# A change to a kernel

A Trainium2 kernel in raw Bass. Each change is traced through the code before it is run; then its result is given, and at the end why.

## The inputs

From the reference program:

~~~python
D_MODEL = 1024
BATCH = 1
SEQ = 256
DEPTH = 2
N_HEADS = 8
N_KV_HEADS = 2
HEAD_DIM = 64
Q_PER_KV = N_HEADS // N_KV_HEADS
ATTN_WIDTH = N_HEADS * HEAD_DIM
KV_WIDTH = N_KV_HEADS * HEAD_DIM
N_BRANCH = 3
CMP_LEN = 32
CMP_STRIDE = 16
CMP_HIDDEN = 128
SEL_LEN = 64
SEL_TOPK = 16
N_LOCAL_SEL = 2
WINDOW = 512
Q_BLOCK = 64
CONV_WIDTH = D_MODEL // 2
CONV_KERNEL = 31
MIX_WIDTH = ATTN_WIDTH + CONV_WIDTH
IN_WIDTH = ATTN_WIDTH + 6 * KV_WIDTH + N_HEADS * N_BRANCH + 2 * CONV_WIDTH
ROPE_THETA = 500000.0
ROPE_DIM = HEAD_DIM // 4
D_FF = 7 * D_MODEL // 2
N_EXPERTS = 8
TOP_K = 2
MOE_BLOCK = 128
EPS = 1e-6
MEM_LEN = 256
MLA_HEADS = 6
MLA_NOPE = 64
MLA_ROPE = 32
MLA_V = 64
MLA_Q_RANK = 256
MLA_KV_RANK = 128
ROPE_THETA_2 = 10000.0
DIFF_HEADS = 6
DIFF_HD = 32
MOBA_HEADS = 4
MOBA_HD = 64
MOBA_BLOCK = 256
MOBA_TOPK = 3
MOBA_Q_CHUNK = 32
Q_BLOCK_2 = 128
CROSS_HEADS = 4
CROSS_HD = D_MODEL // CROSS_HEADS
D_FF_2 = 4 * D_MODEL
NEG = -1e30
N_ALIBI = DIFF_HEADS + MOBA_HEADS
def setup_inputs(seed=0):
    out = dict(first_inputs(seed))
    for name, value in second_inputs(seed + 1).items():
        if name != "x":
            out[name + "_2"] = value
    return out
def setup_inputs(seed=0):
    import zlib
    import numpy as np
    out = dict(_drawn_inputs(seed))
    spreads = {}
    factors = {'q_norm_g': 4.873,
     'k_norm_g': 3.84,
     'cmp_pos_k': 6.464,
     'attn_norm_2': 4.487,
     'mla_q_norm_2': 8.0,
     'mla_kv_norm_2': 8.0,
     'diff_lambda_q1_2': 5.278,
     'diff_lambda_k1_2': 8.0,
     'diff_sub_norm_2': 7.083,
     'cross_norm_2': 8.0,
     'mem_norm_2': 8.0,
     'mlp_norm_2': 2.89,
     'final_norm_2': 2.845}
    for name, (base, spread) in spreads.items():
        noise = np.random.default_rng([zlib.crc32(name.encode()), seed]).standard_normal(out[name].shape)
        drawn = base * np.exp(spread * noise) if base else spread * noise
        out[name] = jnp.asarray(drawn.astype(out[name].dtype))
    for name, factor in factors.items():
        out[name] = (out[name] * factor).astype(out[name].dtype)
    return out
~~~

## The kernel

This version passes the check below. Parts that the changes do not touch are left out, as marked.

~~~python
from contextlib import ExitStack
import numpy as np
import concourse.bass as bass
from concourse import mybir
F32 = mybir.dt.float32
F32R = mybir.dt.float32r
I32 = mybir.dt.int32
U32 = mybir.dt.uint32
ALU = mybir.AluOpType
ACT = mybir.ActivationFunctionType
AX = mybir.AxisListType.X
P = 128
S = 256
T = S // P
D = 1024
KC = D // P
# ... lines 17 to 20 left out
HEADS, KV_HEADS, HD = 8, 2, 64
QPK = HEADS // KV_HEADS
CMP_LEN, CMP_STRIDE, CMP_HID = 32, 16, 128
NCMP = (S - CMP_LEN) // CMP_STRIDE + 1
CONV_CH, TAPS = 512, 31
CC = CONV_CH // P
# ... lines 27 to 33 left out
MLA_H, NOPE, MROPE, MLA_V, QR, KVR = 6, 64, 32, 64, 256, 128
DIFF_H, DIFF_D = 6, 32
MOBA_H = 4
CROSS_H, CROSS_D = 4, 256
CKV0, KR0, DQ0, DK0, DV0, MQ0, MK0, MV0 = 256, 384, 416, 800, 1184, 1568, 1824, 2080
# ... lines 39 to 45 left out
HALF = KC // 2
# ... lines 47 to 52 left out
B1W = 4 * HD
B2W = HD + 4 * DIFF_D
# ... lines 55 to 61 stand in the diff
        def sb(name, shape, dt=F32):
            return ctx.enter_context(nc.sbuf_tensor(name, shape, dt))
        def sem(name):
            return ctx.enter_context(nc.semaphore(name))
        PS = ctx.enter_context(nc.psum_tensor("PS", [P, 8, BANK], F32))
# ... lines 67 to 69 left out
        X = sb("X", [P, T, D])
        H = sb("H", [P, T, D])
        HTh = sb("HTh", [P, KC, S], F32R)
        latent_at = nc.sbuf_base
        HTl = sb("HTl", [P, KC, S], F32R)
        lat = nc.alloc_sbuf_tensor_at("lat", [P, KC * S], F32, offset=latent_at)
        proj = sb("proj", [P, T, IN2])
# ... lines 77 to 82 left out
        ident = sb("ident", [P, P])
        ones = sb("ones", [P, P])
        mean_w = sb("mean_w", [P, P])
        before = sb("before", [P, P])
        slot_no = sb("slot_no", [P, P])
        causal = sb("causal", [P, S])
        cmask = sb("cmask", [P, T, 16])
        cvalid = sb("cvalid", [P, T])
        dist = sb("dist", [P, T, S])
# ... lines 92 to 96 left out
        posi = sb("posi", [P, 8], I32)
        posf = sb("posf", [P, 8])
        rowi = sb("rowi", [P, S], I32)
        inv = sb("inv", [P, 24])
        ang = sb("ang", [P, 56])
# ... lines 102 to 107 stand in the diff
        mx = sb("mx", [P, 2, 4])
        nb = sb("nb", [P, 2, 4])
# ... lines 110 to 112 left out
        hid = sb("hid", [P, 2, 30])
# ... lines 114 to 122 left out
        QT = scr[:, 0:24 * S].rearrange("p (m s) -> p m s", s=S)
        CT = scr[:, 4096:4096 + CC * (S + TAPS - 1)].rearrange("p (c s) -> p c s", c=CC)
        Y = scr[:, 5248:5248 + CC * S].rearrange("p (c s) -> p c s", c=CC)
# ... lines 126 to 128 left out
        QM = lat[:, 0:T * MLA_H * 96].rearrange("p (t h d) -> p t h d", t=T, h=MLA_H)
        CQT = lat[:, 1152:1152 + 3 * S].rearrange("p (k s) -> p k s", s=S)
        KVH = scr[:, 19 * S:19 * S + T * MLA_H * P].rearrange("p (t n) -> p t n", t=T)
        MEM = scr[:, 0:T * D].rearrange("p (t d) -> p t d", t=T)
# ... lines 133 to 155 left out
        lin_out = sem("lin_out")
        turned = sem("turned")
        turn_out = sem("turn_out")
        pow_in = sem("pow_in")
        pow_out = sem("pow_out")
        norm_rows = sem("norm_rows")
        norm_tr = sem("norm_tr")
        norm_hi = sem("norm_hi")
        norm_T = sem("norm_T")
# ... lines 165 to 170 left out
        o_full = sem("o_full")
# ... lines 172 to 175 left out
        hid_tr = sem("hid_tr")
# ... lines 177 to 182 stand in the diff
        ln_sq = sem("ln_sq")
# ... lines 184 to 188 left out
        trig_in = sem("trig_in")
        trig_ok = sem("trig_ok")
        mem_ld = sem("mem_ld")
        fin_ld = sem("fin_ld")
        x_done = sem("x_done")
# ... lines 194 to 220 left out
        out_st = sem("out_st")
        def col1(layer, name, n=1, off=0):
            c = layer * C1W + C1[name] + off
            return cols[:, c:c + n]
        def col2(layer, name, n=1, off=0):
            c = 2 * C1W + layer * C2W + C2[name] + off
            return cols[:, c:c + n]
        router_w = cols[:, 2 * (C1W + C2W):].rearrange("p (k e) -> p k e", e=EXPERTS)
        def raw_slot(r, k, n, rows=P):
# ... lines 230 to 234 left out
        def unit(t, kl, scores, bias, scale, values, dv, end, kbs=None):
            return dict(t=t, kl=kl, scores=scores, bias=bias, scale=scale, values=values, dv=dv,
                        end=end, kbs=kbs or [P] * (kl // P))
        def tok(t):
            return slice(t * P, t * P + P)
# ... lines 240 to 261 left out
        def mla_units():
            out_ = []
            for h0, n in ((0, 4), (4, 2)):
                for t in range(T):
                    kl = (t + 1) * P
                    hs = range(h0, h0 + n)
                    sc = [[(QT[0:NOPE, h, tok(t)], QT[0:NOPE, 12 + h, 0:kl]),
                           (QT[0:MROPE, 6 + h, tok(t)], QT[0:MROPE, 18, 0:kl])] for h in hs]
                    val = [[KVH[:, kb, h * P + NOPE:h * P + P] for kb in range(t + 1)] for h in hs]
                    out_.append(unit(t, kl, sc, ("shared", causal[:, S - kl:]), 96 ** -0.5, val, MLA_V,
                                     ("plain", h0 * MLA_V)))
            return out_
        def diff_units():
            out_ = []
            for g in range(3):
                for t in range(T):
                    kl = (t + 1) * P
                    ms = range(4 * g, 4 * g + 4)
                    sc = [[(QT[0:DIFF_D, m, tok(t)], QT[0:DIFF_D, 12 + m, 0:kl])] for m in ms]
                    val = [[proj[:, kb, DV0 + (m // 2) * 64:DV0 + (m // 2) * 64 + 64]
                            for kb in range(t + 1)] for m in ms]
                    scale = DIFF_D ** -0.5
                    bias = ("slopes", dist[:, t, 0:kl], [-SLOPES[m // 2] / scale for m in ms])
                    out_.append(unit(t, kl, sc, bias, scale, val, 64, ("diff", 384 + g * 128)))
            return out_
        def moba_units():
            out_ = []
            for t in range(T):
                kl = (t + 1) * P
                sc = [[(QT[0:64, m, tok(t)], QT[0:64, 4 + m, 0:kl])] for m in range(MOBA_H)]
                val = [[proj[:, kb, MV0 + m * 64:MV0 + m * 64 + 64] for kb in range(t + 1)]
                       for m in range(MOBA_H)]
                scale = 64 ** -0.5
                bias = ("slopes", dist[:, t, 0:kl], [-SLOPES[DIFF_H + m] / scale for m in range(MOBA_H)])
                out_.append(unit(t, kl, sc, bias, scale, val, 64, ("plain", 768)))
            return out_
# ... lines 298 to 307 left out
        def heads_batch(src, base, width, n_heads, dst0, dst=None):
# ... lines 309 to 330 left out
        for src, base, width, step, n, dst0 in ((QMf, 0, NOPE, 96, 6, 0), (QMf, NOPE, MROPE, 96, 6, 6),
                                                (KVH, 0, NOPE, P, 6, 12), (proj, KR0, MROPE, 0, 1, 18)):
# ... lines 333 to 336 left out
        t_diff = heads_batch(proj, DQ0, DIFF_D, 12, 0) + heads_batch(proj, DK0, DIFF_D, 12, 12)
        t_moba = heads_batch(proj, MQ0, 64, 4, 0) + heads_batch(proj, MK0, 64, 4, 4)
# ... lines 339 to 402 left out
        def _(sp):
# ... lines 404 to 492 left out
            sp.wait_ge(e_lo, done)
            freed = range(base - RING, base)
            for layer in range(LAYERS):
# ... lines 496 to 499 left out
                plain(rows_of(a["mla_w_ukv_2"][layer], 0, 1, 0, 768), 1, 768, 4 * T)
# ... lines 501 to 519 stand in the diff
            def power(*widths):
                for n in widths:
                    c.pow += 1
                    pool.wait_ge(pow_in, c.pow)
                    pool.tensor_tensor(rs[:, 0:n], st[:, 0:n], mhalf[:].to_broadcast([P, n]),
                                       ALU.pow).then_inc(pow_out, 1)
# ... lines 526 to 558 left out
        def _(pe):
# ... lines 560 to 574 left out
            def lin_bank():
                if c.lin >= 4:
                    pe.wait_ge(lin_out, c.lin - 3)
                c.lin += 1
                return 4 + (c.lin - 1) % 4
            def linear(n):
                banks = [lin_bank() for _ in range(T)]
# ... lines 582 to 587 stand in the diff
                                         (slice(None), i), kc == 0, kc == KC - 1)
# ... lines 589 to 601 left out
            def turn(batches):
                for srcs, dst, gain in batches:
                    if c.turn >= 4:
                        pe.wait_ge(turn_out, c.turn - 3)
                    off = 0
                    for s in srcs:
                        rows, width = s.shape[0], s.shape[1]
                        mm = pe.transpose(PS[0:width, c.turn % 4, off:off + rows], s, ident[0:rows, 0:rows])
# ... lines 610 to 625 stand in the diff
            def attention(units):
                pe.wait_ge(lin_out, c.lin)
                pe.wait_ge(turn_out, c.turn)
# ... lines 629 to 673 left out
                pe.wait_ge(o_out, c.unit)
            def ffn(chunks, gated):
                parts = 2 if gated else 1
                def hidden(j):
                    for g in range(parts):
                        for half in range(2):
# ... lines 680 to 685 stand in the diff
                                    kc = half * HALF + i
                                    mm = product(PS[:, bank, :], HTh[:, kc, tok(t)], HTl[:, kc, tok(t)], w,
# ... lines 688 to 699 left out
                def down(j):
                    for half in range(2):
                        w = split_slot(piece(), 2, D)
                        for t in range(T):
                            if half == 0:
                                pe.wait_ge(hid_T, c.hid + 2 * j + t + 1)
                            for i in range(2):
                                k = 2 * half + i
                                for n in range(2):
# ... lines 709 to 714 stand in the diff
                        hidden(j)
# ... lines 716 to 719 left out
                c.hid += 2 * chunks
# ... lines 721 to 726 stand in the diff
                            mm = pe.matmul(PS[:, bank, t * 8:t * 8 + 8], h[:, kc, tok(t)].bitcast(F32),
                                           router_w[:, kc, :], start=(kc == 0 and n == 0),
# ... lines 729 to 738 left out
                base = c.piece
# ... lines 740 to 816 left out
                pe.wait_ge(e_acc, steps * 4 + 4)
# ... lines 818 to 824 stand in the diff
                turn(t_conv)
                for c0, n in IN1_BLOCKS[3:]:
                    linear(n)
                pe.wait_ge(lin_out, c.lin)
# ... lines 829 to 867 left out
                pe.wait_ge(turn_out, c.turn)
# ... lines 869 to 905 stand in the diff
                turn(t_cross)
                attention(cross_units())
                turn(t_mix2)
# ... lines 909 to 915 stand in the diff
            c = Count()
            past_moe = [False]
            def ahead():
                limit = len(raw_of) if past_moe[0] else before_moe
                while c.split < min(c.piece + AHEAD, limit):
                    i = c.split
                    r = raw_of[i]
                    act.wait_ge(w_ld[r % RING], 16 * (r // RING + 1))
                    if i >= SPLITS and not before_moe <= i < before_moe + SPLITS:
                        act.wait_ge(*pe_done[i - SPLITS])
                    n = size_of[i]
                    act.activation(Wh[:, i % SPLITS, 0:n], ring[:, r % RING, 0:n], ACT.Copy).then_inc(w_hi, 1)
                    c.split += 1
# ... lines 929 to 939 stand in the diff
            def turn_mix(batches):
                for srcs, dst, gain in batches:
                    act.wait_ge(turned, c.turn + 1)
                    act.activation(dst, PS[:, c.turn % 4, :].rearrange("p (m s) -> p m s", m=2),
                                   ACT.Copy).then_inc(mix_hi, 1)
                    c.turn += 1
            def take(dst, func=ACT.Copy, n=None, rows=P, more=None):
# ... lines 947 to 949 left out
                width = n or dst.shape[-1]
# ... lines 951 to 955 left out
            def turn(batches):
                for srcs, dst, gain in batches:
                    act.wait_ge(turned, c.turn + 1)
                    width = srcs[0].shape[1]
                    n = sum(s.shape[0] for s in srcs)
                    src = PS[0:width, c.turn % 4, 0:n].rearrange("p (m s) -> p m s", m=dst.shape[1])
                    if gain is None:
                        act.activation(dst, src, ACT.Copy).then_inc(turn_out, 1)
                    else:
                        act.activation(dst, src, ACT.Copy, scale=gain).then_inc(turn_out, 1)
                    c.turn += 1
# ... lines 967 to 1025 left out
            def moe(gains):
# ... lines 1027 to 1047 left out
                with act.Fori(0, steps) as it:
# ... lines 1049 to 1079 left out
                    for j in range(1, J1):
                        split_to(6 * j + AHEAD)
                        high_turned(j - 1)
                        if j == 1:
                            act.wait_ge(e_dt, it + 1)
                            act.activation(dispT[:].rearrange("p t s -> p (t s)"), PS[:, 6, 0:2 * P],
                                           ACT.Copy).then_inc(e_dts, 1)
                        split_to(at_gate_up(j) + AHEAD)
                        silu(j)
                    split_to(MOE_PIECES)
# ... lines 1090 to 1100 stand in the diff
                    for t in range(T):
                        if k < 4:
# ... lines 1103 to 1130 left out
            for layer in range(LAYERS):
# ... lines 1132 to 1134 left out
                for c0, n in IN2_BLOCKS:
                    c.piece += 2
# ... lines 1137 to 1142 stand in the diff
                        take(QMf[:, t, half * 288:half * 288 + 288])
# ... lines 1144 to 1155 stand in the diff
                norm(col2(layer, "mem", 8))
                for n in range(4):
# ... lines 1158 to 1175 left out
        def _(dve):
# ... lines 1177 to 1179 left out
            def seq(ins):
                done[0] += 1
                ins.then_inc(dve_seq, 1)
                dve.wait_ge(dve_seq, done[0])
# ... lines 1184 to 1186 left out
            def ahead():
                limit = len(raw_of) if past_moe[0] else before_moe
                while c.split < min(c.piece + AHEAD, limit):
                    i = c.split
                    r, n = raw_of[i], size_of[i]
                    dve.wait_ge(w_hi, i + 1)
                    dve.tensor_tensor(Wl[:, i % SPLITS, 0:n], ring[:, r % RING, 0:n],
                                      Wh[:, i % SPLITS, 0:n].bitcast(F32), ALU.subtract).then_inc(w_lo, 1)
                    c.split += 1
            def low_scaled(dst, src, hi, gains, width):
                for k in range(HALF):
                    ins = dve.scalar_tensor_tensor(out=dst[:, k, :], in0=src[:, k * width:(k + 1) * width],
                                                   scalar=gains[:, k:k + 1], in1=hi[:, k, :].bitcast(F32),
                                                   op0=ALU.mult, op1=ALU.subtract)
                return ins
            def turn_mix(batches, batches_hi):
                for (_, lo, _), (_, hi, _) in zip(batches, batches_hi):
                    c.mix += 1
                    dve.wait_ge(mix_hi, c.mix)
# ... lines 1206 to 1230 stand in the diff
                return 4 + (c.lin - 1) % 4
            def add_out():
                for n in range(2):
                    c.piece += 2
                    ahead()
                    for t in range(T):
# ... lines 1237 to 1243 stand in the diff
            def rotate(x1, x2, cos, sin, n, half, signal=None):
                p = x1.shape[0]
                r = [rt[0:p, i, 0:n * half].rearrange("p (n h) -> p n h", n=n) for i in range(4)]
                cb = cos.unsqueeze(1).to_broadcast([p, n, half])
                sb_ = sin.unsqueeze(1).to_broadcast([p, n, half])
                dve.tensor_tensor(r[0], x1, cb, ALU.mult)
                dve.tensor_tensor(r[1], x2, sb_, ALU.mult)
                dve.tensor_tensor(r[2], x2, cb, ALU.mult)
                seq(dve.tensor_tensor(r[3], x1, sb_, ALU.mult))
                dve.tensor_tensor(x1, r[0], r[1], ALU.subtract)
                last = dve.tensor_tensor(x2, r[2], r[3], ALU.add)
                if signal is None:
                    seq(last)
                else:
                    last.then_inc(signal, 1)
            def conv_ops(layer, k0, k1):
                for k in range(k0, k1):
                    j, ch = divmod(k, CC)
                    src = CT[:, ch, j:j + S]
                    w = col1(layer, "cw", 1, ch * TAPS + j)
                    if j == 0:
                        dve.tensor_scalar(Y[:, ch, :], src, w, col1(layer, "cb", 1, ch), ALU.mult,
                                          ALU.add).then_inc(conv_step, 1)
                    else:
                        dve.wait_ge(conv_step, layer * CC * TAPS + k - CC + 1)
                        dve.scalar_tensor_tensor(out=Y[:, ch, :], in0=src, scalar=w, in1=Y[:, ch, :],
                                                 op0=ALU.mult, op1=ALU.add).then_inc(conv_step, 1)
# ... lines 1271 to 1336 left out
            def ffn(chunks, gated):
                parts = 2 if gated else 1
                p0 = c.piece
                for j in range(chunks):
# ... lines 1341 to 1352 left out
                    for t in range(T):
                        dve.wait_ge(hid_hi, c.hid + 2 * j + t + 1)
                        bank = 2 * t + 1 if gated else 2 * t + j % 2
                        dve.tensor_tensor(hTl[:, :, tok(t)], PS[:, bank, :].rearrange("p (k s) -> p k s", k=4),
                                          hTh[:, :, tok(t)].bitcast(F32), ALU.subtract).then_inc(hid_T, 1)
                c.hid += 2 * chunks
# ... lines 1359 to 1369 stand in the diff
                lg = rt8[:, 2:4, 0:8]
                dve.tensor_copy(lg, PS[:, bank, 0:16].rearrange("p (t e) -> p t e", t=T)).then_inc(lin_out, 1)
                dve.wait_ge(lin_out, c.lin)
                top = rt8[:, 4:6, 0:8]
                for t in range(T):
                    ins = dve.max(top[:, t, :], lg[:, t, :])
                seq(ins)
                for t in range(T):
                    ins = dve.max_index(idx8[:, t, :], top[:, t, :], lg[:, t, :])
# ... lines 1379 to 1381 left out
                for k in range(2):
                    for t in range(T):
                        ins = dve.tensor_scalar(rt8[:, 9 + 2 * k + t, 0:8], slot_no[:, 0:8], idf[:, t, k:k + 1], None,
# ... lines 1385 to 1475 left out
                for k in range(4):
# ... lines 1477 to 1520 stand in the diff
                ahead()
                dve.wait_ge(lin_out, base + 4)
# ... lines 1523 to 1529 stand in the diff
                    for g in range(2):
                        for h in range(2):
                            src = QT[0:HD, 12 + 2 * v + g, 16 * h:16 * h + 240].rearrange("p (n b) -> p b n", b=16)
                            pe_ = cpos[:, layer, v, 16 * h:16 * h + 16]
                            ins = dve.tensor_tensor(kblk[:, v, 16 * h:16 * h + 16, g * NCMP:(g + 1) * NCMP], src,
                                                    bc4(pe_, NCMP), ALU.add)
                ins.then_inc(blk_ready, 1)
# ... lines 1537 to 1540 left out
                for t in range(T):
                    for c0, n, gi in regions:
                        view = proj[:, t, c0:c0 + n * HD]
                        sq = scr_sq[:, 0:n * HD]
# ... lines 1545 to 1551 stand in the diff
                    for c0, n, gi in regions:
                        view = proj[:, t, c0:c0 + n * HD].rearrange("p (h d) -> p h d", d=HD)
                        gain = bc[:, layer * B1W + gi * HD:layer * B1W + (gi + 1) * HD]
                        heads_norm(view, 0, n, HD, gain, o)
# ... lines 1556 to 1561 stand in the diff
                seq(dve.tensor_tensor(sq, kk, kk, ALU.mult))
                seq(dve.tensor_reduce(st[0:NCMP, 0:2], sq, AX, ALU.add))
                mean_eps(2, HD)
# ... lines 1565 to 1573 stand in the diff
                bank = bank_of()
                mean = PS[:, bank, 0:S].unsqueeze(1).to_broadcast([P, CC, S])
                dve.tensor_tensor(Y, Y, mean, ALU.subtract).then_inc(lin_out, 1)
                dve.wait_ge(lin_out, c.lin)
# ... lines 1578 to 1582 left out
                for t in range(T):
                    dve.tensor_scalar(diag[:, t, :], ident[:], rs[:, t:t + 1], None, ALU.mult).then_inc(
                        (lin_out, ln_diag)[t], 1)
                bank = bank_of()
                dve.tensor_tensor(Y, Y, PS[:, bank, 0:S].unsqueeze(1).to_broadcast([P, CC, S]),
                                  ALU.mult).then_inc(lin_out, 1)
                ahead()
# ... lines 1590 to 1602 stand in the diff
                    lq, lk = (bc[:, b0 + HD + (2 * k + i) * DIFF_D:b0 + HD + (2 * k + i + 1) * DIFF_D] for i in range(2))
                    seq(dve.tensor_tensor_reduce(rt[:, k, 0:DIFF_D], lq, lk, 1.0, 0.0, ALU.mult, ALU.add,
                                                 lam[:, k:k + 1]))
                dve.tensor_copy(lam[:, 2:4], mhalf[:].to_broadcast([P, 2])).then_inc(lam_in, 1)
# ... lines 1607 to 1610 left out
                for k in (1, 3):
                    ins = dve.tensor_scalar(lam4[:, k:k + 1], lam[:, 2:3], -lam0, None, ALU.add)
# ... lines 1613 to 1623 left out
                for t, c0, n, o in parts:
                    view = proj[:, t, c0:c0 + n]
                    ins = dve.tensor_scalar(view, view, rs[:, o:o + 1], None, ALU.mult)
# ... lines 1627 to 1643 stand in the diff
                    seq(dve.tensor_reduce(st[:, 6 * t:6 * t + 6], junk[:, 0:384].rearrange("p (h d) -> p h d", d=64),
# ... lines 1645 to 1647 left out
                for t in range(T):
                    view = H[:, t, 384:768].rearrange("p (h d) -> p h d", d=64)
# ... lines 1650 to 1663 stand in the diff
                c.lin += 12
# ... lines 1665 to 1676 stand in the diff
def by_partition(v):
# ... lines 1678 to 1693 left out
    rows = []
# ... lines 1695 to 1714 left out
~~~

## The check

Each version is built for the chip and then run in the instruction-level simulator with its race detector on. The run must end, and the outputs must be finite and agree with the reference within bounds. A version can fail by a data race, a semaphore race, a deadlock, NaN or inf, wrong values, a read of memory that it has not written, or a refusal by the build. The simulator fills memory that was never written with NaN and refuses most reads of bytes that still belong to an earlier tile.

## Change 1, to the kernel above

~~~diff
--- before.py
+++ after.py
@@ -55,7 +55,7 @@
 class Count:
     def __init__(self):
         self.raw = self.split = self.piece = self.half = self.lin = self.turn = self.mix = 0
-        self.norm = self.pow = self.unit = self.pt = self.hid = self.down = self.misc = 0
+        self.norm = self.seen = self.pow = self.unit = self.pt = self.hid = self.down = self.ffn = self.misc = 0
 def build(nc, a, out):
     ctx = ExitStack()
     with ctx:
@@ -102,6 +102,7 @@
         red = sb("red", [P, 2, 56])
         trig = sb("trig", [P, 2, 56])
         st = sb("st", [P, 48])
+        sumsq = sb("sumsq", [P, 2, T])
         diag = sb("diag", [P, T, P])
         rs = sb("rs", [P, 48])
         rt = sb("rt", [P, 4, 192])
@@ -177,6 +178,7 @@
         hid_hi = sem("hid_hi")
         hid_T = sem("hid_T")
         down_done = sem("down_done")
+        down_first = sem("down_first")
         rows_ready = sem("rows_ready")
         conv_step = sem("conv_step")
         blk_ready = sem("blk_ready")
@@ -501,19 +503,19 @@
                 c.lin += 4 * T
                 for n in range(2):
                     lin_block(a["w_out_2"][layer], n * 512, 512)
-                c.unit += 12
-                sp.wait_ge(o_full, 24 + c.unit)
+                sp.wait_ge(o_full, 24 + c.unit + 12)
                 sp.dma_start(MEM, a["mem_2"].rearrange("b (t p) d -> p (b t) d", p=P)).then_inc(mem_ld, 16)
-                c.unit += 4
+                c.unit += 16
                 for name, blocks in (("cross_wkv_2", 4), ("cross_wq_2", 2), ("cross_wo_2", 2)):
                     for n in range(blocks):
                         lin_block(a[name][layer], n * 512, 512)
                 ffn([a["mlp_w1_2"][layer]], a["mlp_w2_2"][layer], J2)
             sp.wait_ge(o_full, 24 + c.unit)
             sp.dma_start(MEM[:, 0, :], a["final_norm_2"].to_broadcast([P, D])).then_inc(fin_ld, 16)
-            sp.wait_ge(x_done, 1)
-            sp.dma_start(out.rearrange("b (t p) d -> p (b t) d", p=P), H[:]).then_inc(out_st, 16)
-            sp.wait_ge(out_st, 16)
+            for t in range(T):
+                sp.wait_ge(x_done, t + 1)
+                sp.dma_start(out[0, tok(t), :], H[:, t, :]).then_inc(out_st, 16)
+            sp.wait_ge(out_st, 16 * T)
         @block.gpsimd
         def _(pool):
             c = Count()
@@ -582,6 +584,7 @@
                 for half in range(2):
                     w = split_slot(piece(), HALF, n)
                     for t in range(T):
+                        normed(half, t)
                         for i in range(HALF):
                             kc = half * HALF + i
                             mm = product(PS[:, banks[t], 0:n], HTh[:, kc, tok(t)], HTl[:, kc, tok(t)], w,
@@ -610,16 +613,21 @@
                         off += rows
                     mm.then_inc(turned, 1)
                     c.turn += 1
-            def norm():
+            def norm(src):
                 for b in range(4):
-                    t, half = divmod(b, 2)
-                    pe.wait_ge(norm_rows, 2 * c.norm + t + 1)
-                    for i in range(4):
-                        kc = half * 4 + i
-                        mm = pe.transpose(PS[:, b, i * P:i * P + P], H[:, t, kc * P:kc * P + P], ident[:])
+                    half, t = divmod(b, 2)
+                    if half == 0:
+                        pe.wait_ge(norm_rows, 2 * c.norm + t + 1)
+                    for i in range(HALF):
+                        kc = half * HALF + i
+                        mm = pe.matmul(PS[:, 2 * t + half, i * P:i * P + P], src[:, t, kc * P:kc * P + P], diag[:, t, :],
+                                       start=True, stop=True)
                     mm.then_inc(norm_tr, 1)
                 c.norm += 1
-                pe.wait_ge(norm_T, 4 * c.norm)
+            def normed(half, t):
+                if c.seen < 4 * (c.norm - 1) + 2 * half + t + 1:
+                    c.seen = 4 * (c.norm - 1) + 2 * half + t + 1
+                    pe.wait_ge(norm_T, c.seen)
             def rows(n=1):
                 c.misc += n
                 pe.wait_ge(rows_ready, c.misc)
@@ -680,6 +688,7 @@
                             w = split_slot(piece(), HALF, 512)
                             for t in range(T):
                                 bank = 2 * t + g if gated else 2 * t + j % 2
+                                normed(half, t)
                                 if g == 1 and half == 0 and j >= 1:
                                     pe.wait_ge(hid_T, c.hid + 2 * (j - 1) + t + 1)
                                 for i in range(HALF):
@@ -709,6 +718,8 @@
                                     mm = product(PS[:, 4 + 2 * t + n, :], hTh[:, k, tok(t)], hTl[:, k, tok(t)], w,
                                                  (slice(None), i, slice(n * 512, n * 512 + 512)),
                                                  j == 0 and k == 0, j == chunks - 1 and k == 3)
+                            if t == 0 and half == 1 and j == chunks - 1:
+                                mm.then_inc(down_first, 1)
                         mm.then_inc(w_half if half == 0 else down_done, 1)
                 for j in range(chunks + 1):
                     if j < chunks:
@@ -721,6 +732,7 @@
                 c.down += chunks
             def moe():
                 bank = lin_bank()
+                normed(1, 1)
                 for t in range(T):
                     for kc in range(KC):
                         for n, h in enumerate((HTh, HTl)):
@@ -818,7 +830,7 @@
             pe.wait_ge(const_ok, CONST_OK)
             pe.wait_ge(const_ld, 16 * 6)
             for layer in range(LAYERS):
-                norm()
+                norm(X)
                 for c0, n in IN1_BLOCKS[0:3]:
                     linear(n)
                 rows()
@@ -869,37 +881,36 @@
                 pe.wait_ge(mixT_ok, layer + 1)
                 for n in range(2):
                     linear(512)
-                norm()
+                norm(X)
                 if layer == 0:
                     ffn(J1, True)
                 else:
                     moe()
             for layer in range(LAYERS):
-                norm()
+                norm(X)
                 for c0, n in IN2_BLOCKS:
                     linear(n)
+                pe.wait_ge(lin_out, c.lin)
+                turn(t_diff)
+                attention(diff_units())
                 rows()
                 turn(t_latent(layer))
                 pe.wait_ge(turn_out, c.turn)
                 linear_plain(lambda kc, t: CQT[:, kc, tok(t)], 2, 576, 288)
                 linear_plain(lambda kc, t: CQT[:, 2, tok(t)], 1, 768, 384)
-                pe.wait_ge(lin_out, c.lin)
-                rows()
+                turn(t_moba)
+                attention(moba_units())
+                rows(2)
                 turn(t_mla)
                 attention(mla_units())
-                turn(t_diff)
-                attention(diff_units())
-                turn(t_moba)
-                attention(moba_units())
-                rows()
                 turn(t_mix2)
                 pe.wait_ge(turn_out, c.turn)
                 for n in range(2):
                     linear(512)
-                norm()
+                norm(MEM)
                 for n in range(4):
                     linear(512)
-                norm()
+                norm(X)
                 for n in range(2):
                     linear(512)
                 pe.wait_ge(lin_out, c.lin)
@@ -909,7 +920,7 @@
                 pe.wait_ge(turn_out, c.turn)
                 for n in range(2):
                     linear(512)
-                norm()
+                norm(X)
                 ffn(J2, False)
         @block.scalar
         def _(act):
@@ -929,11 +940,11 @@
             def norm(gains):
                 ahead()
                 for b in range(4):
-                    t, half = divmod(b, 2)
+                    half, t = divmod(b, 2)
                     act.wait_ge(norm_tr, 4 * c.norm + b + 1)
                     for i in range(HALF):
                         k = half * HALF + i
-                        ins = act.activation(HTh[:, k, tok(t)], PS[:, b, i * P:i * P + P], ACT.Copy,
+                        ins = act.activation(HTh[:, k, tok(t)], PS[:, 2 * t + half, i * P:i * P + P], ACT.Copy,
                                              scale=gains[:, k:k + 1])
                     ins.then_inc(norm_hi, 1)
                 c.norm += 1
@@ -1090,11 +1101,12 @@
                     high_turned(J1 - 1)
                     high_rows(it * 2 + 3)
                 output(steps)
-            act.wait_ge(trig_in, 1)
-            act.activation(trig[:].rearrange("p a b -> p (a b)"), red[:].rearrange("p a b -> p (a b)"),
-                           ACT.Sin).then_inc(trig_ok, 1)
             for layer in range(LAYERS):
                 norm(col1(layer, "attn", 8))
+                if layer == 0:
+                    act.wait_ge(trig_in, 1)
+                    act.activation(trig[:].rearrange("p a b -> p (a b)"), red[:].rearrange("p a b -> p (a b)"),
+                                   ACT.Sin).then_inc(trig_ok, 1)
                 for k, (c0, n) in enumerate(IN1_BLOCKS):
                     c.piece += 2
                     ahead()
@@ -1137,6 +1149,8 @@
                     ahead()
                     for t in range(T):
                         take(proj[:, t, c0:c0 + n])
+                turn(t_diff)
+                attention(diff_units())
                 turn(t_latent(layer))
                 for half in range(2):
                     for t in range(T):
@@ -1144,12 +1158,10 @@
                 for half in range(2):
                     for t in range(T):
                         take(KVH[:, t, half * 384:half * 384 + 384])
+                turn(t_moba)
+                attention(moba_units())
                 turn(t_mla)
                 attention(mla_units())
-                turn(t_diff)
-                attention(diff_units())
-                turn(t_moba)
-                attention(moba_units())
                 turn_mix(t_mix2)
                 c.lin += 4
                 c.piece += 4
@@ -1206,25 +1218,36 @@
                     dve.tensor_tensor(lo, PS[:, c.turn % 4, :].rearrange("p (m s) -> p m s", m=2),
                                       hi.bitcast(F32), ALU.subtract).then_inc(turn_out, 1)
                     c.turn += 1
-            def mean_eps(n, width):
+            def mean_eps(n, width, meanwhile=None):
                 dve.tensor_scalar(st[:, 0:n], st[:, 0:n], 1.0 / width, EPS, ALU.mult, ALU.add).then_inc(pow_in, 1)
+                if meanwhile:
+                    meanwhile()
                 power()
-            def norm(src, gains=None):
-                for t in range(T):
-                    seq(dve.tensor_tensor_reduce(H[:, t, :], src[:, t, :], src[:, t, :], 1.0, 0.0, ALU.mult,
-                                                 ALU.add, st[:, t:t + 1]))
+            def square(src, t, n):
+                part = slice(n * 512, n * 512 + 512)
+                return dve.tensor_tensor_reduce(H[:, t, part], src[:, t, part], src[:, t, part], 1.0, 0.0, ALU.mult,
+                                                ALU.add, sumsq[:, n, t:t + 1])
+            def powers(src=None):
+                if src is not None:
+                    for t in range(T):
+                        for n in range(2):
+                            ins = square(src, t, n)
+                    seq(ins)
+                seq(dve.tensor_tensor(st[:, 0:T], sumsq[:, 0, :], sumsq[:, 1, :], ALU.add))
                 mean_eps(T, D)
                 for t in range(T):
-                    dve.tensor_scalar(H[:, t, :], src[:, t, :], rs[:, t:t + 1], None, ALU.mult).then_inc(norm_rows, 1)
+                    dve.tensor_scalar(diag[:, t, :], ident[:], rs[:, t:t + 1], None, ALU.mult).then_inc(norm_rows, 1)
+            def norm(gains, keep=False):
+                if keep:
+                    for t in range(T):
+                        dve.tensor_scalar(H[:, t, :], X[:, t, :], rs[:, t:t + 1], None, ALU.mult)
                 ahead()
-                if gains is not None:
-                    for b in range(4):
-                        t, half = divmod(b, 2)
-                        ks = slice(half * HALF, (half + 1) * HALF)
-                        dve.wait_ge(norm_hi, 4 * c.norm + b + 1)
-                        low_scaled(HTl[:, ks, tok(t)], PS[:, b, :], HTh[:, ks, tok(t)], gains[:, ks],
-                                   P).then_inc(norm_T, 1)
-                    c.norm += 1
+                for b in range(4):
+                    half, t = divmod(b, 2)
+                    ks = slice(half * HALF, (half + 1) * HALF)
+                    dve.wait_ge(norm_hi, 4 * c.norm + b + 1)
+                    low_scaled(HTl[:, ks, tok(t)], PS[:, 2 * t + half, :], HTh[:, ks, tok(t)], gains[:, ks], P).then_inc(norm_T, 1)
+                c.norm += 1
             def bank_of():
                 c.lin += 1
                 dve.wait_ge(lin_full, c.lin)
@@ -1237,7 +1260,9 @@
                         bank = bank_of()
                         row = X[:, t, n * 512:n * 512 + 512]
                         dve.tensor_tensor(row, PS[:, bank, :], row, ALU.add).then_inc(lin_out, 1)
-                dve.wait_ge(lin_out, c.lin)
+                        dve.wait_ge(lin_out, c.lin)
+                        ins = square(X, t, n)
+                seq(ins)
             def heads_norm(src, s0, n, width, gain, rs0):
                 seq(dve.tensor_tensor(src, src, bc4(rs[:, rs0:rs0 + n][0:src.shape[0]], width), ALU.mult))
                 seq(dve.tensor_tensor(src, src, gain.unsqueeze(1).to_broadcast([src.shape[0], n, width]), ALU.mult))
@@ -1359,11 +1384,18 @@
                 c.down += chunks
                 c.piece = p0 + (2 * parts + 2) * chunks
                 ahead()
-                dve.wait_ge(down_done, c.down)
+                c.ffn += 1
                 for t in range(T):
+                    if t == 0:
+                        dve.wait_ge(down_first, c.ffn)
+                    else:
+                        dve.wait_ge(down_done, c.down)
                     for half in range(2):
                         row = X[:, t, half * 512:half * 512 + 512]
                         ins = dve.tensor_tensor(row, PS[:, 4 + 2 * t + half, :], row, ALU.add)
+                    seq(ins)
+                    for half in range(2):
+                        ins = square(X, t, half)
                 seq(ins)
             def moe(layer):
                 bank = bank_of()
@@ -1477,44 +1509,48 @@
                     accumulate(k, steps)
                 dve.wait_ge(e_acc, steps * 4 + 4)
                 past_moe[0] = True
+            def angles():
+                seq(dve.tensor_copy(posf[:, 0:5], posi[:, 0:5]))
+                for t in range(T):
+                    dve.tensor_scalar(ang[:, t * 8:t * 8 + 8], inv[:, 0:8], posf[:, t:t + 1], None, ALU.mult)
+                    dve.tensor_scalar(ang[:, 24 + t * 16:40 + t * 16], inv[:, 8:24], posf[:, 2 + t:3 + t], None, ALU.mult)
+                seq(dve.tensor_scalar(ang[:, 16:24], inv[:, 0:8], posf[:, 4:5], None, ALU.mult))
+                turns = rt[:, 0:2, 0:56]
+                phase = (0.0, float(np.float32(np.pi / 2)))
+                magic = 12582912.0
+                two_pi = 2.0 * np.pi
+                p1 = float(np.float32(6.28125))
+                p2 = float(np.float32(np.round((two_pi - p1) * 2 ** 20) / 2 ** 20))
+                p3 = float(np.float32(two_pi - p1 - p2))
+                for k in range(2):
+                    seq(dve.tensor_scalar(turns[:, k, :], ang[:], phase[k], 1.0 / two_pi, ALU.add, ALU.mult))
+                seq(dve.tensor_scalar(turns, turns, magic, None, ALU.add))
+                seq(dve.tensor_scalar(turns, turns, magic, None, ALU.subtract))
+                seq(dve.tensor_copy(red[:], ang[:].unsqueeze(1).to_broadcast([P, 2, 56])))
+                for part in (p1, p2, p3):
+                    seq(dve.scalar_tensor_tensor(out=red[:], in0=turns, scalar=-part, in1=red[:], op0=ALU.mult,
+                                                 op1=ALU.add))
+                seq(dve.tensor_scalar(red[:, 1, :], red[:, 1, :], phase[1], None, ALU.add))
+                lim = 3.1415925
+                dve.tensor_scalar(red[:], red[:], lim, -lim, ALU.min, ALU.max).then_inc(trig_in, 1)
+                seq(dve.tensor_copy(dist[:, 0, :], rowi[:]))
+                seq(dve.tensor_scalar(dist[:, 1, :], dist[:, 0, :], posf[:, 3:4], None, ALU.subtract))
+                seq(dve.tensor_scalar(dist[:, 0, :], dist[:, 0, :], posf[:, 2:3], None, ALU.subtract))
+                seq(dve.scalar_tensor_tensor(out=dist[:], in0=dist[:], scalar=-1.0, in1=dist[:], op0=ALU.mult,
+                                             op1=ALU.max))
+                dve.tensor_tensor(dist[:, 1, :], dist[:, 1, :], causal[:], ALU.subtract)
+                seq(dve.tensor_tensor(dist[:, 0, 0:P], dist[:, 0, 0:P], causal[:, P:S], ALU.subtract))
+                dve.wait_ge(trig_ok, 1)
+            def sin_cos(c0, n):
+                return trig[:, 0, c0:c0 + n], trig[:, 1, c0:c0 + n]
             dve.wait_ge(const_ok, CONST_OK)
             dve.wait_ge(const_ld, 16 * 6)
             dve.wait_ge(x_ld, 16)
-            seq(dve.tensor_copy(posf[:, 0:5], posi[:, 0:5]))
-            for t in range(T):
-                dve.tensor_scalar(ang[:, t * 8:t * 8 + 8], inv[:, 0:8], posf[:, t:t + 1], None, ALU.mult)
-                dve.tensor_scalar(ang[:, 24 + t * 16:40 + t * 16], inv[:, 8:24], posf[:, 2 + t:3 + t], None, ALU.mult)
-            seq(dve.tensor_scalar(ang[:, 16:24], inv[:, 0:8], posf[:, 4:5], None, ALU.mult))
-            turns = rt[:, 0:2, 0:56]
-            phase = (0.0, float(np.float32(np.pi / 2)))
-            magic = 12582912.0
-            two_pi = 2.0 * np.pi
-            p1 = float(np.float32(6.28125))
-            p2 = float(np.float32(np.round((two_pi - p1) * 2 ** 20) / 2 ** 20))
-            p3 = float(np.float32(two_pi - p1 - p2))
-            for k in range(2):
-                seq(dve.tensor_scalar(turns[:, k, :], ang[:], phase[k], 1.0 / two_pi, ALU.add, ALU.mult))
-            seq(dve.tensor_scalar(turns, turns, magic, None, ALU.add))
-            seq(dve.tensor_scalar(turns, turns, magic, None, ALU.subtract))
-            seq(dve.tensor_copy(red[:], ang[:].unsqueeze(1).to_broadcast([P, 2, 56])))
-            for part in (p1, p2, p3):
-                seq(dve.scalar_tensor_tensor(out=red[:], in0=turns, scalar=-part, in1=red[:], op0=ALU.mult,
-                                             op1=ALU.add))
-            seq(dve.tensor_scalar(red[:, 1, :], red[:, 1, :], phase[1], None, ALU.add))
-            lim = 3.1415925
-            dve.tensor_scalar(red[:], red[:], lim, -lim, ALU.min, ALU.max).then_inc(trig_in, 1)
-            seq(dve.tensor_copy(dist[:, 0, :], rowi[:]))
-            seq(dve.tensor_scalar(dist[:, 1, :], dist[:, 0, :], posf[:, 3:4], None, ALU.subtract))
-            seq(dve.tensor_scalar(dist[:, 0, :], dist[:, 0, :], posf[:, 2:3], None, ALU.subtract))
-            seq(dve.scalar_tensor_tensor(out=dist[:], in0=dist[:], scalar=-1.0, in1=dist[:], op0=ALU.mult,
-                                         op1=ALU.max))
-            dve.tensor_tensor(dist[:, 1, :], dist[:, 1, :], causal[:], ALU.subtract)
-            seq(dve.tensor_tensor(dist[:, 0, 0:P], dist[:, 0, 0:P], causal[:, P:S], ALU.subtract))
-            dve.wait_ge(trig_ok, 1)
-            def sin_cos(c0, n):
-                return trig[:, 0, c0:c0 + n], trig[:, 1, c0:c0 + n]
             for layer in range(LAYERS):
-                norm(X, col1(layer, "attn", 8))
+                powers(X if layer == 0 else None)
+                norm(col1(layer, "attn", 8))
+                if layer == 0:
+                    angles()
                 base = c.lin
                 seq(dve.memset(CT[:, :, 0:TAPS - 1], 0.0))
                 c.piece += 4
@@ -1523,7 +1559,18 @@
                 dve.tensor_tensor(proj[:, :, GLU_A0:GLU_A0 + 512], proj[:, :, GLU_A0:GLU_A0 + 512],
                                   proj[:, :, GLU_G0:GLU_G0 + 512], ALU.mult).then_inc(rows_ready, 1)
                 turn_base = c.turn
-                c.piece += 6
+                taps = CC * TAPS
+                given = [0]
+                def convolve(n):
+                    n = min(n, taps - given[0])
+                    conv_ops(layer, given[0], given[0] + n)
+                    given[0] += n
+                for _ in range(2):
+                    c.piece += 2
+                    ahead()
+                    dve.wait_ge(turn_out, turn_base + 2)
+                    convolve(8)
+                c.piece += 2
                 ahead()
                 dve.wait_ge(turn_out, turn_base + 2 + 2)
                 for v in range(2):
@@ -1545,7 +1592,7 @@
                         seq(dve.tensor_tensor(sq, view, view, ALU.mult))
                         seq(dve.tensor_reduce(st[:, o:o + n], sq.rearrange("p (h d) -> p h d", d=HD), AX, ALU.add))
                         o += n
-                mean_eps(24, HD)
+                mean_eps(24, HD, lambda: convolve(10))
                 o = 0
                 for t in range(T):
                     sin, cos = sin_cos(t * 8, 8)
@@ -1556,6 +1603,7 @@
                         o += n
                         rotate(view[:, :, 0:8], view[:, :, 8:16], cos, sin, n, 8,
                                rows_ready if o == 24 else None)
+                convolve(20)
                 dve.wait_ge(lin_out, base + 13)
                 kk = kc_sb[0:NCMP, 0:2, :]
                 sq = scr_sq[0:NCMP, 0:2 * HD].rearrange("p (h d) -> p h d", d=HD)
@@ -1565,9 +1613,9 @@
                 heads_norm(kk, 0, 2, HD, bc[0:NCMP, layer * B1W + HD:layer * B1W + 2 * HD], 0)
                 sin, cos = sin_cos(16, 8)
                 rotate(kk[:, :, 0:8], kk[:, :, 8:16], cos[0:NCMP, :], sin[0:NCMP, :], 2, 8, rows_ready)
+                early = given[0]
                 def between(i, n):
-                    k = CC * TAPS
-                    conv_ops(layer, k * i // n, k * (i + 1) // n)
+                    convolve((taps - early) * (i + 1) // n - (taps - early) * i // n)
                 c.turn += 2 + 2 + 6 + 1
                 attention(nsa_units(), between)
                 c.lin = base + 13
@@ -1590,13 +1638,15 @@
                 dve.wait_ge(mixT_hi, layer + 1)
                 dve.tensor_tensor(HTl[:, CC:, :], Y, HTh[:, CC:, :].bitcast(F32), ALU.subtract).then_inc(mixT_ok, 1)
                 add_out()
-                norm(X, col1(layer, "ffn", 8))
+                powers()
+                norm(col1(layer, "ffn", 8), keep=layer == 1)
                 if layer == 0:
                     ffn(J1, True)
                 else:
                     moe(layer)
             for layer in range(LAYERS):
-                norm(X, col2(layer, "attn", 8))
+                powers(X if layer == 0 else None)
+                norm(col2(layer, "attn", 8))
                 base = c.lin
                 b0 = 2 * B1W + layer * B2W
                 for k in range(2):
@@ -1627,17 +1677,7 @@
                 ins.then_inc(rows_ready, 1)
                 c.piece += 8
                 ahead()
-                dve.wait_ge(lin_out, base + 18)
-                for t in range(T):
-                    sin, cos = sin_cos(24 + 16 * t, 16)
-                    kr = proj[:, t, KR0:KR0 + MROPE].unsqueeze(1)
-                    rotate(kr[:, :, 0:16], kr[:, :, 16:32], cos, sin, 1, 16)
-                    q = QM[:, t, :, :]
-                    rotate(q[:, :, NOPE:NOPE + 16], q[:, :, NOPE + 16:NOPE + 32], cos, sin, MLA_H, 16,
-                           rows_ready if t == T - 1 else None)
-                attention(mla_units())
                 attention(diff_units())
-                attention(moba_units())
                 for t in range(T):
                     view = H[:, t, 384:768]
                     seq(dve.tensor_tensor(junk[:, 0:384], view, view, ALU.mult))
@@ -1650,14 +1690,26 @@
                     seq(dve.tensor_tensor(view, view, bc4(rs[:, 6 * t:6 * t + 6], 64), ALU.mult))
                     ins = dve.tensor_tensor(view, view, bc[:, b0:b0 + 64].unsqueeze(1).to_broadcast([P, 6, 64]), ALU.mult)
                 ins.then_inc(rows_ready, 1)
+                dve.wait_ge(lin_out, base + 18)
+                for t in range(T):
+                    sin, cos = sin_cos(24 + 16 * t, 16)
+                    kr = proj[:, t, KR0:KR0 + MROPE].unsqueeze(1)
+                    rotate(kr[:, :, 0:16], kr[:, :, 16:32], cos, sin, 1, 16)
+                    q = QM[:, t, :, :]
+                    rotate(q[:, :, NOPE:NOPE + 16], q[:, :, NOPE + 16:NOPE + 32], cos, sin, MLA_H, 16,
+                           rows_ready if t == T - 1 else None)
+                attention(moba_units())
+                attention(mla_units())
                 c.lin = base + 18
                 c.turn += len(t_latent(layer)) + len(t_mla) + len(t_diff) + len(t_moba)
                 turn_mix(t_mix2_lo, t_mix2)
+                dve.wait_ge(mem_ld, 16 * (layer + 1))
+                powers(MEM)
                 add_out()
-                dve.wait_ge(mem_ld, 16 * (layer + 1))
-                norm(MEM, col2(layer, "mem", 8))
+                norm(col2(layer, "mem", 8))
                 c.piece += 8
-                norm(X, col2(layer, "cross", 8))
+                powers()
+                norm(col2(layer, "cross", 8))
                 c.piece += 4
                 ahead()
                 attention(cross_units())
@@ -1665,12 +1717,15 @@
                 c.turn += len(t_cross)
                 turn_mix(t_mix2_lo, t_mix2)
                 add_out()
-                norm(X, col2(layer, "mlp", 8))
+                powers()
+                norm(col2(layer, "mlp", 8))
                 ffn(J2, False)
-            norm(X)
-            dve.wait_ge(norm_rows, 2 * c.norm + 2)
+            seq(dve.tensor_tensor(st[:, 0:T], sumsq[:, 0, :], sumsq[:, 1, :], ALU.add))
+            mean_eps(T, D)
             dve.wait_ge(fin_ld, 16)
-            dve.tensor_tensor(H[:], H[:], MEM[:, 0, :].unsqueeze(1).to_broadcast([P, T, D]), ALU.mult).then_inc(x_done, 1)
+            for t in range(T):
+                dve.scalar_tensor_tensor(out=H[:, t, :], in0=X[:, t, :], scalar=rs[:, t:t + 1], in1=MEM[:, 0, :],
+                                         op0=ALU.mult, op1=ALU.mult).then_inc(x_done, 1)
 WEIGHTS = ["w_in", "w_out", "cmp_w1_k", "cmp_w1_v", "ffn_w_gate", "ffn_w_up", "ffn_w_down", "moe_w_gate", "moe_w_up",
            "moe_w_down", "w_in_2", "mla_w_uq_2", "mla_w_ukv_2", "w_out_2", "cross_wq_2", "cross_wkv_2", "cross_wo_2",
            "mlp_w1_2", "mlp_w2_2", "x", "mem_2", "positions_2", "final_norm_2"]
~~~

### Trace

1. The hunks in order.
- Count gains `seen` and `ffn`. There is a new SBUF tile `sumsq` [P,2,T] and a new semaphore `down_first`.
- SP: the MEM wait is rewritten; the output goes out in two DMAs.
- PE `linear`, `hidden` and `moe` call `normed`. `norm(src)` is a matmul by `diag` into bank 2t+half.
- PE and ACT in the second loop: order diff, latent, moba, mla.
- ACT: `norm` takes the new bank order; the Sin moves after the first norm.
- DVE: `square`, `powers`, `norm(gains, keep)`, squares in `add_out` and `ffn`, `angles`, `convolve`, reordered attention, `powers(MEM)` before `add_out`, and a fused last norm.

2. Norm values. `pe.matmul(PS[...], src[:, t, kc...], diag[:, t, :])` gives out[m,n] = sum_k src[k,m]·diag[k,n], which is src[n,m]·rs[n]: the transposed scaled row. Each of the four matmuls has start and stop on disjoint columns. A later start clears the bank's bits but not its data, as the Trainium skill's PSUM page says, and nothing accumulates afterwards. The values hold.

3. Norm banks. b=0..3 gives (half,t) = (0,0),(0,1),(1,0),(1,1), banks 0,2,1,3. PE, ACT and DVE use the same formula. ACT waits `4*c.norm+b+1` on norm_tr and DVE the same on norm_hi, so no bank has two engines at once.

4. Does PE reuse a norm bank too early, with the full norm_T wait gone? `normed(half,t)` waits 4(norm-1)+2·half+t+1. In `hidden`, j=0, g=0, half=0: t=0 waits 1 and writes bank 0, freed by b=0; t=1 waits 2 and writes bank 2, freed by b=1. Half 1 waits 3 and 4. Bank 1 or 3 is written only at g=1 or j=1, after all four. `linear` uses banks 4 to 7, and its last `normed(1,1)` precedes any turn. `moe` waits `normed(1,1)` first. After a mix `seen` is already at the maximum, so no false wait arises.

5. `diag` reuse. It is also written for the convolution's layer norm, where DVE then passes `bank_of()` for the consuming matmul. In `norm`, DVE waits all four norm_hi, which follow norm_tr, so PE has finished with diag before the next `powers`. For MEM, diag is written before `add_out`; PE reads it after linear(512) twice; `powers()` overwrites it only after `norm(col2(layer, "mem", 8))`. That is ordered.

6. `sumsq` origin. Layer 0 of both loops computes it from X. Layer 1 uses `ffn`'s squares. After `add_out`, all four squares precede `seq(ins)`. `powers(MEM)` fills it and consumes it into st under `seq` before `add_out` rewrites it. Nothing unwritten is read.

7. H as junk of `square`. In `add_out` H has been read by the mix transposes; DVE waited on mix_hi for every batch, which follows `turned`. `keep=layer == 1` rewrites H for the MoE; later DVE norm_T increments follow it, and PE's `normed(1,1)` covers it.

8. Pool widths. The order of `power` calls on DVE stays: norm, latent, the differential norm, MEM, X. `mean_eps(24, HD, lambda: ...)` raises pow_in once. pow_out stays in step.

9. FFN tail. `down_first` rises at t=0, half=1, j=chunks-1 on the last matmul into bank 5. DVE adds banks 4 and 5 while PE writes 6 and 7. Matmuls complete in program order, as the TensorE page says. `c.ffn` is 1, 2, 3 over three calls. Reuse of banks 4 to 7 follows PE's next norm, which waits norm_rows raised after those adds.

10. Reordered latent attention. PE turns: diff, latent, moba, mla; ACT the same, so turn banks match. lin: 10 from IN2, 4 and 4, so base+18 holds. rows_ready: latent, differential norm, rotation; PE takes `rows()`, then `rows(2)` before t_mla, covering both. The latent signal comes before DVE's attention(diff), so PE's `rows()` is met. No cycle.

11. Aliases. Diff uses QT 0..23 (scr 0..6143); KVH starts at 19·256 = 4864 and overlaps QT 19..23. ACT writes KVH only from `linear_plain`, after PE finished diff. Moba uses QT 0..7, mla QT 0..18, both clear of KVH. lat covers HTl; CQT is written after transposes that follow all IN2 linears. KVH is read by PE in t_mla after attention(moba) waited lin_out.

12. MEM covers QT 0..7. Its DMA waits o_full for 12 units (6+2+4) and mla is last, so its reads are done. DVE now waits mem_ld before `add_out`. Can SP be stuck on w_out_2 slots needing that DVE? DVE has already split the IN2 pieces and AHEAD more. The four w_out loads need RING+AHEAD of at least 4; both constants are left out.

13. Early convolution. t_conv is the first turn after turn_base, and `turn_base + 2` covers CT given the passing count 2+2+6+1. Operations given early: 8+8+10+20 = 46; `between` telescopes over the remaining 78, totalling 124, and conv_step matches. Y (scr 5248..6271) is clear of QT 0..15 and CT (up to 5239).

14. Does anything else share Y? `scr_sq` is written between the early taps, and its definition is left out, as is `junk`'s. No printed line puts either over Y, or `junk` over lat or QT.

15. Trig. DVE's `angles` runs after its norm and ACT's Sin after its norm; neither waits on PE's linears. No cycle.

16. Ending. x_done rises per t; SP waits 1, then 2, and finally out_st 32. MEM[:,0,:] is covered by fin_ld, and H is written by DVE before each DMA.

17. Forecast. No printed line shows a certain fault. The riskiest new access is the early write into Y beside scr_sq, resting on left-out views. The riskiest printed one is `hidden` writing banks 0 and 2 early, closed by `normed(half, t)`. A pass is expected.

Verdict before the run: it passes the check (chance of passing: 71 in 100).

### Result

The version passed the check.

## Why change 1 passed

A near version failed with a data race:

~~~text
PsumBankConflict: PSUM bank conflict (core 0): PE WRITE(PS) and the earlier Activation READ(PS) both use PSUM bank 2, partitions 0-31, and nothing orders them: the earlier instruction is Activation instruction #145 and engine PE is only synchronized with Activation instructions through #141.
Prior Instruction I-9627 : ACT Activation out=[dt.float32r@HTh_set+1792:[[2048, 128], [1, 128]]] in=[dt.float32@PS_set+1408:[[4096, 128], [1, 128]], 0, dt.float32@cols_set+15:[[438, 128], [1, 1]], 0] func=ActivationFunctionType.Copy  update:S[norm_hi]++1
[cut]
~~~

From that version to this one:

~~~diff
--- before.py
+++ after.py
@@ -621,5 +621,5 @@
                     for i in range(HALF):
                         kc = half * HALF + i
-                        mm = pe.matmul(PS[:, b, i * P:i * P + P], src[:, t, kc * P:kc * P + P], diag[:, t, :],
+                        mm = pe.matmul(PS[:, 2 * t + half, i * P:i * P + P], src[:, t, kc * P:kc * P + P], diag[:, t, :],
                                        start=True, stop=True)
                     mm.then_inc(norm_tr, 1)
@@ -945,5 +945,5 @@
                     for i in range(HALF):
                         k = half * HALF + i
-                        ins = act.activation(HTh[:, k, tok(t)], PS[:, b, i * P:i * P + P], ACT.Copy,
+                        ins = act.activation(HTh[:, k, tok(t)], PS[:, 2 * t + half, i * P:i * P + P], ACT.Copy,
                                              scale=gains[:, k:k + 1])
                     ins.then_inc(norm_hi, 1)
@@ -1247,5 +1247,5 @@
                     ks = slice(half * HALF, (half + 1) * HALF)
                     dve.wait_ge(norm_hi, 4 * c.norm + b + 1)
-                    low_scaled(HTl[:, ks, tok(t)], PS[:, b, :], HTh[:, ks, tok(t)], gains[:, ks], P).then_inc(norm_T, 1)
+                    low_scaled(HTl[:, ks, tok(t)], PS[:, 2 * t + half, :], HTh[:, ks, tok(t)], gains[:, ks], P).then_inc(norm_T, 1)
                 c.norm += 1
             def bank_of():
~~~

The weak place is the removal of `pe.wait_ge(norm_T, 4 * c.norm)` from PE's `norm`. PE now starts the FFN after `normed(0, 0)`, a wait for one norm_T increment, and writes `bank = 2 * t + g if gated else 2 * t + j % 2`: bank 0 for t=0, then bank 2 after `normed(0, 1)`, a wait for two.

With `PS[:, 2 * t + half, ...]` on all three engines, blocks b=0..3 sit in banks 0, 2, 1, 3. The second norm_T increment follows DVE's read of bank 2, which itself waited for ACT's norm_hi on that block. So the wait frees exactly the bank written next. Banks 1 and 3 are first written after `normed(1, 0)` and `normed(1, 1)`.

In the near version the bank was b. Bank 2 then held (half 1, t 0), freed only at the third increment, while PE wrote it after the second. The message shows this: ACT's read `PS_set+1408` is 2·512+3·128, bank 2, column block 3, and its output `HTh_set+1792` is 7·256, so k=7, t=0. PE was synchronized with ACT only through #141; that read is #145, four activations later, one block. The part of the message that is shown does not print PE's instruction; likely it is the FFN's first matmul into bank 2.

The rule comes from the message and the PSUM page: two engines on one bank and quadrant must be ordered.

The trace in hindsight. The forecast was right. Step 4 decided it: it took `hidden` through j=0 and matched each wait to the bank freed, which is the point where the near version failed; step 3 supplied the bank order 0, 2, 1, 3 on three engines.

The counts of 46 early taps and 78 remaining, the total of 124, and the lin total 10+4+4 = 18 hold on recount, taking the five IN2 blocks that base+18 implies. 

Steps 12 and 14 rested on left-out lines: the ring and AHEAD sizes, and the views `scr_sq` and `junk`. Step 13 leaned on the passing turn count, since the batch lists are left out. The pass settles these doubts for the simulator; a chip was not run.

To carry over. When one full wait is split into per-block waits, list for each block the PSUM bank it occupies and the bank the next writer takes after that wait; the count must cover every reader of that same bank.
